# A change to a kernel

A Trainium2 kernel in Tile. Each change is traced through the code before it is run; then its result is given, and at the end why.

## The inputs

From the reference program:

~~~python
D_MODEL = 1024
BATCH = 1
SEQ = 1024
DEPTH = 1
CHUNK = 64
HEAD_DIM = 64
N_HEADS_FOX = 8
N_HEADS_CHUNK = 8
WIDTH_FOX = N_HEADS_FOX * HEAD_DIM
WIDTH_CHUNK = N_HEADS_CHUNK * HEAD_DIM
LEFT_CHUNKS = 8
BAND_CHUNKS = LEFT_CHUNKS + 1
REL_CLIP = 128
Q_BLOCK = 128
D_FF = 2816
CONV_WIDTH = 3
LN_EPS = 1e-5
N_MOD = 6
PROJ_SIZES = (WIDTH_FOX, WIDTH_FOX, WIDTH_FOX, N_HEADS_FOX,
              WIDTH_CHUNK, WIDTH_CHUNK, WIDTH_CHUNK, D_MODEL, D_MODEL)
PROJ_COLS = sum(PROJ_SIZES)
kernel_name = "fox_chunkattn_gated_hybrid_deepnorm_adaln"
_drawn_inputs = setup_inputs
def setup_inputs(seed: int = 0) -> dict:
    key = jax.random.key(seed)
    ks = jax.random.split(key, 20)
    beta = (8.0 * DEPTH) ** -0.25
    f32 = jnp.float32
    nrm = lambda k, shape: jax.random.normal(k, shape, f32)
    col_scale = np.concatenate([
        np.ones(2 * WIDTH_FOX), beta * np.ones(WIDTH_FOX), 0.5 * np.ones(N_HEADS_FOX),
        np.ones(2 * WIDTH_CHUNK), beta * np.ones(WIDTH_CHUNK), np.ones(2 * D_MODEL)]).astype(np.float32)
    w_in = nrm(ks[2], (DEPTH, D_MODEL, PROJ_COLS)) * (D_MODEL ** -0.5) * jnp.asarray(col_scale)
    b_f = jnp.linspace(1.0, 5.0, N_HEADS_FOX, dtype=f32)[None, :] + 0.1 * nrm(ks[3], (DEPTH, N_HEADS_FOX))
    rel_bias = 0.5 * nrm(ks[4], (DEPTH, N_HEADS_CHUNK, 2 * REL_CLIP + 1))
    w_br_fox = nrm(ks[5], (DEPTH, WIDTH_FOX, D_MODEL)) * WIDTH_FOX ** -0.5
    w_br_chunk = nrm(ks[6], (DEPTH, WIDTH_CHUNK, D_MODEL)) * WIDTH_CHUNK ** -0.5
    w_out = nrm(ks[7], (DEPTH, D_MODEL, D_MODEL)) * (D_MODEL ** -0.5) * beta
    w_up = nrm(ks[8], (DEPTH, D_MODEL, 2 * D_FF)) * D_MODEL ** -0.5
    conv_w = 0.3 * nrm(ks[9], (DEPTH, CONV_WIDTH, 2 * D_FF)) + jnp.array([0.0, 0.0, 1.0], f32)[None, :, None]
    conv_b = 0.01 * nrm(ks[10], (DEPTH, 2 * D_FF))
    w_down = nrm(ks[11], (DEPTH, D_FF, D_MODEL)) * (D_FF ** -0.5) * beta
    w_ada = 0.2 * nrm(ks[12], (DEPTH, D_MODEL, N_MOD * D_MODEL)) * D_MODEL ** -0.5
    b_ada = 0.01 * nrm(ks[13], (DEPTH, N_MOD * D_MODEL))
    ln1_g = 1.0 + 0.05 * nrm(ks[14], (DEPTH, D_MODEL))
    ln1_b = 0.01 * nrm(ks[15], (DEPTH, D_MODEL))
    ln2_g = 1.0 + 0.05 * nrm(ks[16], (DEPTH, D_MODEL))
    ln2_b = 0.01 * nrm(ks[17], (DEPTH, D_MODEL))
    x = nrm(ks[0], (BATCH, SEQ, D_MODEL))
    c = nrm(ks[1], (BATCH, D_MODEL))
    return {"x": x, "c": c, "w_in": w_in, "b_f": b_f, "rel_bias": rel_bias,
            "w_br_fox": w_br_fox, "w_br_chunk": w_br_chunk, "w_out": w_out,
            "w_up": w_up, "conv_w": conv_w, "conv_b": conv_b, "w_down": w_down,
            "w_ada": w_ada, "b_ada": b_ada, "ln1_g": ln1_g, "ln1_b": ln1_b,
            "ln2_g": ln2_g, "ln2_b": ln2_b}
def setup_inputs(seed=0):
    import zlib
    import numpy as np
    out = dict(_drawn_inputs(seed))
    spreads = {}
    factors = {'rel_bias': 6.987, 'conv_b': 8.0, 'b_ada': 6.538, 'ln1_b': 5.338, 'ln2_b': 5.76}
    for name, (base, spread) in spreads.items():
        noise = np.random.default_rng([zlib.crc32(name.encode()), seed]).standard_normal(out[name].shape)
        drawn = base * np.exp(spread * noise) if base else spread * noise
        out[name] = __import__('jax').numpy.asarray(drawn.astype(out[name].dtype))
    for name, factor in factors.items():
        out[name] = (out[name] * factor).astype(out[name].dtype)
    return out
~~~

## The kernel

This version passes the check below. Parts that the changes do not touch are left out, as marked.

~~~python
import math
from itertools import chain, count, cycle
from contextlib import ExitStack
import numpy as np
import concourse.bass as bass
import concourse.tile as tile
from concourse import mybir
from concourse._compat import with_exitstack
F32 = mybir.dt.float32
F32R = mybir.dt.float32r
AF = mybir.ActivationFunctionType
ALU = mybir.AluOpType
PSUM = bass.MemoryType.PSUM
DRAM = bass.MemoryType.DRAM
P = 128
S = 1024
D = 1024
NT = S // P
KD = D // P
H = 512
DFF = 2816
NFF = DFF // P
NHEAD = 8
DH = 64
ALPHA = 2.0 ** 0.25
EPS = 1e-5
SCALE = 1.0 / math.sqrt(DH)
NEG = -1e30
BIG = 3e38
HEAD = 8
EARLY = 3
KEEP = 14
FIRST = 3
LAST = 6
ROWS = 4
@with_exitstack
def body(ctx, tc, a, out):
    nc = tc.nc
    ve, se, pe, po, sy = nc.vector, nc.scalar, nc.tensor, nc.gpsimd, nc.sync
    uid = [0]
    def nm(s):
        uid[0] += 1
        return f"{s}_{uid[0]}"
    def opened(**kw):
        cm = tc.tile_pool(reuse_waits="tile", **kw)
        return cm, cm.__enter__()
    const = ctx.enter_context(tc.tile_pool(name="const", bufs=1))
    small = ctx.enter_context(tc.tile_pool(name="small", bufs=4))
    dram = ctx.enter_context(tc.tile_pool(name="dram", bufs=1, space=DRAM))
    wp = ctx.enter_context(tc.tile_pool(name="wp", bufs=2))
    def ctile(name, shape, src=None, dt=F32):
        t = const.tile(shape, dt, name=name, tag=name)
        if src is not None:
            se.dma_start(out=t, in_=src)
        return t
# ... lines 56 to 63 left out
    cond = ctile("cond", [P, KD])
    se.activation(out=cond, in_=ccol, func=AF.Silu)
    od = dram.tile([2, 8, P, H], F32, name="od", tag="od")
    gd = dram.tile([2, 16, P, H], F32, name="gd", tag="gd")
    xd = dram.tile([NT, P, D], F32, name="xd", tag="xd")
    hx = dram.tile([KD, P, H], F32, name="hx", tag="hx")
    md = dram.tile([HEAD, 2, P, H], F32, name="md", tag="md")
    yd = dram.tile([NFF, P, S], F32, name="yd", tag="yd")
    fd = dram.tile([NHEAD * NT, P], F32, name="fd", tag="fd")
    def load_w(src, shape):
        st = wp.tile(shape, F32, name=nm("ws"), tag="ws")
        sy.dma_start(out=st, in_=src)
        return st
    def split(st, shape, pool=None):
        n = 2 if pool is None else 1
        hi = (pool or wp).tile(shape, F32R, name=nm("wh"), tag="wh", bufs=n)
        lo = (pool or wp).tile(shape, F32R, name=nm("wl"), tag="wl", bufs=n)
        se.copy(out=hi, in_=st)
        po.tensor_sub(out=lo, in0=st, in1=hi)
        return hi, lo
    def split_w(src, shape, pool=None):
        return split(load_w(src, shape), shape, pool)
    def split_scaled(pool, tag, src, row, dst, eng=None):
        st = pool.tile([P, D], F32, name=nm("ws"), tag=tag, bufs=2 if tag == "ws" else 1)
        sy.dma_start(out=st, in_=src)
        ve.tensor_tensor(out=st, in0=st, in1=row, op=ALU.mult)
        se.copy(out=dst[0], in_=st)
        (eng or po).tensor_sub(out=dst[1], in0=st, in1=dst[0])
        return dst
    def norm_scale(src):
        st = small.tile([P, 2, 6], F32, name=nm("st"), tag="st")
        ve.bn_stats(out=st[:, 0, :], in_=src[:, 0:512])
        ve.bn_stats(out=st[:, 1, :], in_=src[:, 512:1024])
        mv = small.tile([P, 2], F32, name=nm("mv"), tag="mv")
        ve.bn_aggr(out=mv, in_=st.rearrange("p a b -> p (a b)"))
        v = small.tile([P, 1], F32, name=nm("v"), tag="v")
        ve.tensor_scalar_add(v, mv[:, 1:2], EPS)
        sd = small.tile([P, 1], F32, name=nm("sd"), tag="sd")
        se.activation(out=sd, in_=mv[:, 1:2], func=AF.Sqrt, bias=epst[:, 0:1])
        y = small.tile([P, 1], F32, name=nm("y"), tag="y")
        ve.reciprocal(out=y, in_=sd)
        t = small.tile([P, 1], F32, name=nm("t"), tag="t")
        ve.scalar_tensor_tensor(out=t, in0=y, scalar=v, in1=y, op0=ALU.mult, op1=ALU.mult)
        ve.tensor_scalar(out=t, in0=t, scalar1=-0.5, scalar2=1.5, op0=ALU.mult, op1=ALU.add)
        r = small.tile([P, 1], F32, name=nm("r"), tag="r")
        ve.tensor_tensor(out=r, in0=y, in1=t, op=ALU.mult)
        return mv, r
    def normalise(dst, src, on_act=False):
        mv, r = norm_scale(src)
        if on_act:
            b = small.tile([P, 1], F32, name=nm("nb"), tag="nb")
            ve.scalar_tensor_tensor(out=b, in0=mv[:, 0:1], scalar=-1.0, in1=r, op0=ALU.mult, op1=ALU.mult)
            se.activation(out=dst, in_=src, func=AF.Identity, scale=r, bias=b)
        else:
            ve.tensor_scalar(out=dst, in0=src, scalar1=mv[:, 0:1], scalar2=r, op0=ALU.subtract, op1=ALU.mult)
    def ada_src(v, c0, n):
        return a["w_ada"][:, v * D + c0 : v * D + c0 + n].rearrange("(k p) n -> p k n", p=P)
    def ada_acc(acc, k, w):
        if k == 0:
            ve.tensor_scalar_mul(acc, w, cond[:, 0:1])
        else:
            ve.scalar_tensor_tensor(out=acc, in0=w, scalar=cond[:, k : k + 1], in1=acc, op0=ALU.mult, op1=ALU.add)
    def ada_bias(ps, v, c0, n, plus_one):
        sl = slice(v * KD + c0 // P, v * KD + (c0 + n) // P)
        ps = ps[:, 0 : n // P]
        if plus_one:
            ve.scalar_tensor_tensor(out=modc[:, sl], in0=ps, scalar=1.0, in1=bada[:, sl], op0=ALU.add, op1=ALU.add)
        else:
            ve.tensor_tensor(out=modc[:, sl], in0=ps, in1=bada[:, sl], op=ALU.add)
    def ada_fold(ps, acc, v, c0, n, plus_one):
        for j in range(n // P):
            pe.matmul(ps[:, j : j + 1], acc[:, j * P : (j + 1) * P], ones[:, 0:1], start=True, stop=True)
        ada_bias(ps, v, c0, n, plus_one)
    def ada_late(v, half, pieces, accs, psum):
        acc = None
        ws = []
        for k in range(KD + 1):
            if k < KD:
                ws.append(pieces())
                sy.dma_start(out=ws[k], in_=ada_src(v, half * H, H)[:, k : k + 1, :])
            if k > 0:
                acc = acc or accs()
                ada_acc(acc, k - 1, ws[k - 1][:, 0, :])
            if k == KD:
                ada_fold(psum(), acc, v, half * H, H, v != 3)
            yield
    def ada_row(ps, row, w, n):
        for k in range(KD):
            pe.matmul(ps[0:1, 0:n], cond[:, k : k + 1], w[:, k, :], start=k == 0, stop=k == KD - 1)
        se.copy(out=row, in_=ps[0:1, 0:n])
    def ada_turn(ps, row, v, c0, n, plus_one):
        for j in range(n // P):
            pe.matmul(ps[:, j : j + 1], row[0:1, j * P : (j + 1) * P], ones[0:1, 0:1], start=True, stop=True)
        ada_bias(ps, v, c0, n, plus_one)
    def spread_row(pool, psp, v, row):
        for half in range(2):
            ps = psp.tile([P, H], F32, name=nm("psrow"), tag="mm")
            for j in range(4):
                c = pool.tile([P, P], F32, name=nm("gc"), tag="gc", bufs=2)
                sl = v * KD + 4 * half + j
                ve.tensor_scalar_mul(c, ones, modc[:, sl : sl + 1])
                pe.matmul(ps[:, j * P : (j + 1) * P], c, ident, start=True, stop=True)
            se.copy(out=row[:, halves(half)], in_=ps)
            yield
    def transposed(psp, tag, tmpp, tiles, js, dst, sc, sh, lo_engs, hb=2):
        for i, j in enumerate(js):
            ps = psp.tile([P, H], F32, name=nm("pst"), tag=tag)
            for t in range(4):
                pe.transpose(ps[:, t * P : (t + 1) * P], tiles[t][:, j * P : (j + 1) * P], ident)
            h32 = tmpp.tile([P, H], F32, name=nm("h32"), tag="h32", bufs=hb)
            se.activation(out=h32, in_=ps, func=AF.Identity, scale=modc[:, sc * KD + j : sc * KD + j + 1],
                          bias=modc[:, sh * KD + j : sh * KD + j + 1])
            hi, lo = dst(j)
            ve.tensor_copy(out=hi, in_=h32)
            lo_engs[i % len(lo_engs)].tensor_sub(out=lo, in0=h32, in1=hi)
    def mm3(ps, wh, wl, xh, xl, start, stop):
        pe.matmul(ps, wh, xh, start=start, stop=False)
        pe.matmul(ps, wh, xl, start=False, stop=False)
        pe.matmul(ps, wl, xh, start=False, stop=stop)
    def halves(half):
        return slice(half * H, (half + 1) * H)
    h1_cm, h1p = opened(name="h1", bufs=1)
    h1h = [h1p.tile([P, S], F32R, name=f"h1h{k}", tag=f"h1h{k}") for k in range(KD)]
    h1l = [h1p.tile([P, S], F32R, name=f"h1l{k}", tag=f"h1l{k}") for k in range(KD)]
    es = ExitStack()
    pmm = es.enter_context(tc.tile_pool(name="pmm", bufs=3, space=PSUM, reuse_waits="tile"))
    pss = es.enter_context(tc.tile_pool(name="pss", bufs=2, space=PSUM, reuse_waits="tile"))
    pst = es.enter_context(tc.tile_pool(name="pst", bufs=2, space=PSUM, reuse_waits="tile"))
    pso = es.enter_context(tc.tile_pool(name="pso", bufs=1, space=PSUM, reuse_waits="tile"))
# ... lines 193 to 195 left out
    class Stream:
        def __init__(self, units):
            self.units = units
            self.parts = [(u, p) for u in range(len(units)) for p in units[u].parts]
            self.loaded, self.ready, self.live, self.age = [], {}, 0, 0
            self.pl = self.ps = self.cur = 0
            self.gen = None
        def load(self):
            if self.pl < len(self.parts) and self.pl - self.ps < 2:
                _, (src, shape) = self.parts[self.pl]
                self.loaded.append((load_w(src, shape), shape))
                self.pl += 1
                return True
            return False
        def split(self):
            if self.loaded and self.live < 2:
                u = self.parts[self.ps][0]
                self.ready.setdefault(u, []).append(split(*self.loaded.pop(0)))
                self.ps += 1
                self.live += 1
                return True
            return False
        def prime(self, u):
            while len(self.ready.get(u, [])) < len(self.units[u].parts):
                if not self.loaded:
                    self.load()
                assert self.split()
        def step(self):
# ... lines 224 to 228 left out
            if cost is None:
# ... lines 230 to 232 left out
                cost = 0.0
            else:
                self.split()
            self.load()
            return cost
        def finish(self, upto):
            while self.cur < upto:
                self.step()
    class Unit:
        def __init__(self, parts, run, cost):
            self.parts, self.run, self.cost = parts, run, cost
    zf = const.tile([P, NT, NHEAD], F32, name="zf", tag="zf")
    v_now = {}
    qk = {}
    def unit_v(br, grp):
        n = 264 if (br, grp) == (1, 0) else 256
        def run(ws):
            tiles = [ap0.tile([P, NT, P], F32R, name=nm("vs"), tag="vs", bufs=6) for _ in range(4)]
            v_now[br, grp] = tiles
            for t in range(NT):
                ps = pmm.tile([P, H], F32, name=nm("psv"), tag="mm")
                for k in range(KD):
                    wh, wl = ws[k // 4]
                    xh, xl = h1h[k][:, t * P : (t + 1) * P], h1l[k][:, t * P : (t + 1) * P]
                    r = (wh[:, k % 4, :], wl[:, k % 4, :])
# ... lines 258 to 269 left out
    def run_f(_):
        n = NT * NHEAD
        z = zf.rearrange("p t h -> p (t h)")
        na = fp.tile([P, n], F32, name="na", tag="na", bufs=1)
        mn = fp.tile([P, n], F32, name="mn", tag="mn", bufs=1)
        ve.tensor_scalar_mul(na, z, -1.0)
        ve.tensor_tensor(out=na, in0=na, in1=z, op=ALU.min)
        ve.tensor_scalar_min(mn, z, 0.0)
        se.activation(out=na, in_=na, func=AF.Exp)
        se.activation(out=na, in_=na, func=AF.Ln, bias=ones[:, 0:1])
        ve.tensor_sub(out=mn, in0=mn, in1=na)
        ps = pst.tile([P, H], F32, name="psf", tag="t")
        pe.matmul(ps[:, 0:n], tri, mn, start=True, stop=True)
        ps2 = pst.tile([P, H], F32, name="psf2", tag="t")
        pe.matmul(ps2[:, 0:n], ones, mn, start=True, stop=True)
        off = fp.tile([P, NT, NHEAD], F32, name="off", tag="off", bufs=1)
# ... lines 286 to 289 left out
        cum = fp.tile([P, NHEAD, NT], F32, name="cum", tag="cum", bufs=1)
        ve.tensor_tensor(out=cum.rearrange("p h t -> p t h"), in0=ps[:, 0:n].rearrange("p (t h) -> p t h", t=NT),
                         in1=off, op=ALU.add)
        ps3 = pst.tile([P, H], F32, name="psf3", tag="t")
        pe.transpose(ps3[0:n, 0:P], cum.rearrange("p h t -> p (h t)"), ident)
        fr = fp.tile([n, P], F32, name="fr", tag="fr", bufs=1)
        se.mul(out=fr, in_=ps3[0:n, 0:P], mul=-1.0 / SCALE)
        sy.dma_start(out=fd, in_=fr)
        yield 1.0
    def qk_tiles(ip, which):
        dst = [ap0.tile([P, S], F32R, name=nm("qm"), tag=("qs", "m1")[which], bufs=4) for _ in range(2)]
        qk.setdefault(ip, []).append(dst)
        return dst
    def qk_half(dst, w, half):
        sl = halves(half)
        ps = pmm.tile([P, H], F32, name=nm("psq"), tag="mm")
        for k in range(KD):
            mm3(ps, w[0][:, k, :], w[1][:, k, :], h1h[k][:, sl], h1l[k][:, sl], k == 0, k == KD - 1)
            if k == 3:
                yield 2.6
        for i in range(2):
            own, other = slice(i * DH, (i + 1) * DH), slice((1 - i) * DH, (2 - i) * DH)
            se.copy(out=dst[i][own, sl], in_=ps[own, :])
            ve.tensor_sub(out=dst[i][other, sl], in0=ps[own, :], in1=dst[i][own, sl])
        yield 2.6
    def unit_qk(ip, *which):
        def run(ws):
            dst = [qk_tiles(ip, w) for w in which]
            for half in range(2):
                for i in range(len(which)):
                    yield from qk_half(dst[i], ws[i], half)
        return Unit([(a["w_qk"][2 * ip + w], [P, KD, P]) for w in which], run, 10.4 * len(which))
    gates = iter([2 * c + b for c in range(KD) for b in range(2)])
    def unit_g():
        gi = next(gates)
        def run(ws):
            wh, wl = ws[0]
            for half in range(2):
                sl = halves(half)
                ps = pmm.tile([P, H], F32, name=nm("psg"), tag="mm")
# ... lines 330 to 333 left out
                sg = ap0.tile([P, H], F32, name=nm("sg"), tag="sg", bufs=2)
                se.activation(out=sg, in_=ps, func=AF.Sigmoid)
                sy.dma_start(out=gd[half, gi], in_=sg)
                yield 2.6
        return Unit([(a["w_g"][gi], [P, KD, P])], run, 10.4)
    def prep(ip, i):
# ... lines 340 to 343 left out
        m2 = ap.tile([P, S], F32R, name=nm("m2"), tag="m2", bufs=2)
        sy.dma_start(out=m2[0:DH, :].bitcast(F32), in_=m1[DH:P, :].bitcast(F32))
        sy.dma_start(out=m2[DH:P, :].bitcast(F32), in_=m1[0:DH, :].bitcast(F32))
        if br == 0:
            b = ap.tile([P, S], F32, name=nm("fb"), tag="bias")
            sy.dma_start(out=b, in_=fd.rearrange("(h t) s -> h (t s)", h=NHEAD)[h].partition_broadcast(P))
        else:
            b = ap.tile([P, 640], F32, name=nm("cb"), tag="bias")
            sy.dma_start(out=b, in_=a["rel_t"][h])
            ve.tensor_scalar_mul(b, b, 1.0 / SCALE)
            po.memset(b[0:DH, 576:640], NEG)
            po.memset(b[DH:P, 0:64], NEG)
        return q[i], m1, m2, b, br, h
    def first_block(br, qi):
        return 0 if br == 0 else max(0, qi - 4)
    def scores(hd, g, i):
        q, m1, m2, bias, br, h = hd
# ... lines 361 to 363 left out
        st = ap.tile([P, S], F32, name=nm("s"), tag="s", bufs=3)
        if nk <= H:
            parts = [(0, max(nk, 256), nk)]
        elif nk == 640 and br == 1:
            parts = [(0, 384, 384), (384, 256, 256)]
        else:
            parts = [(0, H, H), (H, max(nk - H, 256), nk - H)]
        prev = None
        for off, n, used in parts:
            ps = pss.tile([P, H], F32, name=nm("pss"), tag="s")
# ... lines 374 to 377 left out
            if br == 0:
                cut = qi * P - off
                segs = [(0, min(used, cut), bias[:, off : off + min(used, cut)])] if cut > 0 else []
                if cut < used:
                    fm = ap.tile([P, P], F32, name=nm("fm"), tag="fm", bufs=1)
                    po.tensor_tensor(out=fm, in0=bias[:, qi * P : (qi + 1) * P], in1=cmask, op=ALU.add)
                    segs.append((cut, used, fm))
            else:
                base = 640 - nk + off
                segs = [(0, used, bias[:, base : base + used])]
            for s0_, s1_, b in segs:
                mnew = small.tile([P, 1], F32, name=nm("mx"), tag="mx", bufs=8)
                ve.tensor_tensor_reduce(
                    out=st[:, off + s0_ : off + s1_], in0=ps[:, s0_:s1_], in1=b, scale=-SCALE,
                    scalar=BIG if prev is None else prev, op0=ALU.add, op1=ALU.min, accum_out=mnew,
                )
                prev = mnew
        sm = small.tile([P, 1], F32, name=nm("sm"), tag="sm")
        se.activation(out=st[:, 0:nk], in_=st[:, 0:nk], func=AF.Exp, scale=-1.0, bias=prev, accum_out=sm)
        rc = small.tile([P, 1], F32, name=nm("rc"), tag="rc")
        ve.reciprocal(out=rc, in_=sm)
        ve.tensor_scalar_mul(st[:, 0:nk], st[:, 0:nk], rc)
        return st
    def pv_span(br, g):
        j0 = first_block(br, 2 * g)
        return j0, 2 * g + 2 - j0
    def pv_tiles(br, g):
        return [
            [ap.tile([P, 4, 256], F32R, name=nm(f"pt{c}"), tag=f"pt{c}", bufs=2) for _ in range((pv_span(br, g)[1] + 3) // 4)]
            for c in range(2)
        ]
    def probs(hd, g, i, st, pt):
# ... lines 410 to 413 left out
        for j in range(j0, 2 * g + 2):
            if j < lo or j > qi:
                for c in range(2):
                    po.memset(pt[c][(j - j0) // 4][:, (j - j0) % 4, i * P : (i + 1) * P].bitcast(F32), 0.0)
        j = lo
        while j <= qi:
            r = (j - j0) % 4
            nb = min(4 - r, qi + 1 - j)
            ps = pst.tile([P, H], F32, name=nm("pst"), tag="t")
# ... lines 423 to 431 left out
    def weighted(hd, g, which, pt, o32):
# ... lines 433 to 435 left out
        ps = pso.tile([P, H], F32, name=nm("pso"), tag="o")
# ... lines 437 to 441 left out
        tmp = ap.tile([P, 256], F32, name=nm("ot"), tag="ot", bufs=1)
        se.copy(out=tmp[own, :], in_=ps[other, 0:256])
        ve.tensor_tensor(out=o32[own, g % 2 * 256 : (g % 2 + 1) * 256], in0=ps[own, 0:256], in1=tmp[own, :], op=ALU.add)
    def mod(v, half):
        return ada_late(
            v, half, lambda: ap.tile([P, 1, H], F32, name=nm("wa"), tag="wa", bufs=2),
            lambda: ap0.tile([P, H], F32, name=nm("acc"), tag="sg", bufs=2),
            lambda: pmm.tile([P, H], F32, name=nm("psada"), tag="mm"),
        )
# ... lines 451 to 464 left out
    xt = [(s1 if t < 4 else s0).tile([P, D], F32, name=f"xt{t}", tag=f"xt{t}") for t in range(NT)]
    W = 256
    def load_x(t):
        sy.dma_start(out=xt[t], in_=a["x"][t * P : (t + 1) * P, :])
    aw = {}
    def load_ada(v, c):
        aw[v, c] = s1.tile([P, KD, W], F32, name=nm("wa"), tag=f"wa{v}", bufs=3)
        sy.dma_start(out=aw[v, c], in_=ada_src(v, c * W, W))
    def small_ps():
        return pss.tile([P, H], F32, name=nm("psada"), tag="s")
    def first_turned(q, js):
        transposed(pst, "t", s0, xt[4 * q : 4 * q + 4], js, lambda j: (h1h[j][:, halves(q)], h1l[j][:, halves(q)]),
                   1, 0, (ve, ve), 4)
# ... lines 478 to 495 left out
    for c in range(4):
        row = None
        if c < ROWS:
            row = s1.tile([1, W], F32, name=nm("row"), tag="row", bufs=2)
            ada_row(small_ps(), row, aw[0, c], W)
        for v in (0, 1):
            if v or row is None:
                acc = s1.tile([P, W], F32, name=nm("acc"), tag=f"acc{v}", bufs=1)
                for k in range(KD):
                    ada_acc(acc, k, aw[v, c][:, k, :])
                ada_fold(small_ps(), acc, v, c * W, W, v == 1)
        if row is not None:
            ada_turn(small_ps(), row, 0, c * W, W, False)
        first_turned(0, (2 * c, 2 * c + 1))
    v_ws = []
    for kk in range(2):
        shape = v_unit.parts[kk][1]
        hi = fp.tile(shape, F32R, name=nm("wh"), tag=f"wh{kk}")
        lo = fp.tile(shape, F32R, name=nm("wl"), tag=f"wl{kk}")
        se.copy(out=hi, in_=v_raw[kk])
        po.tensor_sub(out=lo, in0=v_raw[kk], in1=hi)
        v_ws.append((hi, lo))
    s1_cm.__exit__(None, None, None)
    ap0 = es.enter_context(tc.tile_pool(name="attn0", bufs=4, reuse_waits="tile"))
# ... lines 520 to 537 left out
    def ensure(n):
        if n < len(steps):
            ip, i, _ = steps[n]
            if (ip, i) not in heads:
                heads[ip, i] = prep(ip, i)
    def cost_of(n):
        ip, _, g = steps[n]
        return 0.62 * pv_span(ip // 4, g)[1]
# ... lines 546 to 550 left out
    for u, (ip, _) in enumerate(plan):
# ... lines 552 to 555 left out
        for n in range(8 * u, 8 * u + 8):
# ... lines 557 to 559 left out
            for qt in range(2):
                if n + 1 < len(steps):
                    nip, ni, ng = steps[n + 1]
                    if (nip, ni) not in heads:
                        while (nip not in qk or len(qk[nip]) < 2 or stream.cur <= done + 1) and nip != ip:
                            spent += stream.step()
                        ensure(n + 1)
# ... lines 567 to 574 left out
            if g % 2 == 0:
                if i == 0:
                    o_now[ip, g // 2] = ap.tile([P, H], F32, name=nm("o32"), tag="o32", bufs=2)
# ... lines 578 to 580 left out
            if g == 1:
                m = n + 3
                if m < len(steps):
                    nip = steps[m][0]
                    if nip == ip or (nip in qk and len(qk[nip]) == 2 and stream.cur >= done + 2):
                        ensure(m)
        stream.finish(upto)
# ... lines 588 to 593 left out
    convp = g1p.tile([P, 2 * NFF, 4], F32, name="convp", tag="convp")
    se.dma_start(out=convp, in_=a["conv_p"])
    g1row = g1p.tile([P, D], F32, name="g1row", tag="g1row")
    o_cm, op_ = opened(name="o", bufs=1, side="right")
    def load_o(half, pool, tag, bufs):
        os_ = {}
        for i in (4, 6, 2, 0):
            st = pool.tile([P, 2, H], F32, name=nm("ost"), tag=tag, bufs=bufs)
            sy.dma_start(out=st, in_=od[half, i : i + 2].rearrange("b p s -> p b s"))
            hi = op_.tile([P, 2, H], F32R, name=nm("oh"), tag=f"oh{i}")
            lo = op_.tile([P, 2, H], F32R, name=nm("ol"), tag=f"ol{i}")
            se.copy(out=hi, in_=st)
            ve.tensor_sub(out=lo, in0=st, in1=hi)
            for b in range(2):
                os_[i + b] = (hi[:, b, :], lo[:, b, :])
        return os_
# ... lines 610 to 613 left out
    def operands(pool, name):
        return [[pool.tile([P, H], F32R, name=f"{name}{c}{k}", tag=f"{name}{c}{k}") for c in range(2)] for k in range(4)]
    ha_cm, hap = opened(name="ha", bufs=1)
    h_11, h_11p12 = operands(hap, "ha"), operands(hap, "hb")
    mxp = ctx.enter_context(tc.tile_pool(name="mxp", bufs=6, space=PSUM, reuse_waits="tile"))
    mxt_cm, mxt = opened(name="mxt", bufs=2, space=PSUM)
    mxb_cm, mxb = opened(name="mxb", bufs=2)
    mx_cm, mx = opened(name="mx", bufs=2)
    slots = count()
    raws = {}
    def raw(c, b, pool, tag, eng=sy):
        if (c, b) not in raws:
            st = pool.tile([P, KD, P], F32, name=nm("ws"), tag=tag, bufs=2)
            eng.dma_start(out=st, in_=a["w_up"][2 * c + b])
            raws[c, b] = [st[:, 0:4, :], st[:, 4:8, :]]
        return raws[c, b]
    def operand(slot, tmp, x, y=None, op=None, eng=ve, lo=po):
        w = slot([P, 2, 4, P], F32R)
        if y is not None:
            t = tmp.tile([P, 4, P], F32, name=nm("wt"), tag="ht", bufs=2)
            eng.tensor_tensor(out=t, in0=x, in1=y, op=op)
            x = t
        se.copy(out=w[:, 0], in_=x)
        lo.tensor_sub(out=w[:, 1], in0=x, in1=w[:, 0])
        return w
    def product(w, h):
        ps = mxp.tile([P, H], F32, name=nm("psu"), tag="mm")
        for k in range(4):
            mm3(ps, w[:, 0, k, :], w[:, 1, k, :], h[k][0], h[k][1], k == 0, k == 3)
        return ps
    def head_slot(shape, dt):
        tag = ("wh", "wl")[next(slots) % 2]
        return wp.tile(shape, dt, name=nm(tag), tag=tag)
    readied = []
    def ready(c):
        if c < HEAD:
            b12, b22 = raw(c, 1, wp, "ws")
            lo = ve if c >= EARLY else po
            readied.append((operand(head_slot, mxb, b12, b22, ALU.subtract, po, lo), operand(head_slot, mxb, b22, lo=lo)))
    def head(c):
        w3, w5 = readied.pop(0)
        for i, ps in ((1, product(w3, h_11)), (0, product(w5, h_11p12))):
            t = mxb.tile([P, H], F32, name=nm("mc"), tag="h32", bufs=4)
            se.copy(out=t, in_=ps)
            se.dma_start(out=md[c, i], in_=t)
        ready(c + 2)
    if True:
        def merge(half, os_, beside):
            ms = []
            held = {}
            def branch(c, b):
                if c not in held:
                    sg = mx.tile([P, 2, H], F32, name=nm("sgl"), tag="sgl", bufs=2)
                    sy.dma_start(out=sg, in_=gd[half, 2 * c : 2 * c + 2].rearrange("b p s -> p b s"))
                    held[c] = (split_w(a["w_br"][c], [P, KD, P], mx if c % 3 == 2 else None), sg)
                (bh, bl), sg = held[c]
                ps = mxp.tile([P, H], F32, name=nm("psb"), tag="mm")
                for k in range(4):
                    kk = 4 * b + k
                    mm3(ps, bh[:, kk, :], bl[:, kk, :], os_[kk][0], os_[kk][1], k == 0, k == 3)
                ve.tensor_tensor(out=sg[:, b, :], in0=ps, in1=sg[:, b, :], op=ALU.mult)
            for c in range(KD):
                branch(c, 1)
                branch(c, 0)
                sg = held.pop(c)[1]
                ve.tensor_tensor(out=sg[:, 0, :], in0=sg[:, 0, :], in1=sg[:, 1, :], op=ALU.add)
                mh = mx.tile([P, H], F32R, name=nm("mh"), tag=f"mh{c}", bufs=1)
                ml = mx.tile([P, H], F32R, name=nm("ml"), tag=f"ml{c}", bufs=1)
                se.copy(out=mh, in_=sg[:, 0, :])
                ve.tensor_sub(out=ml, in0=sg[:, 0, :], in1=mh)
                ms.append((mh, ml))
                for _ in range(2):
                    next(beside, None)
            return ms
        def mix(half, ms, beside, wide=None):
            ps = [
                [(mxt if t == 3 else mxp).tile([P, H], F32, name=nm("psm"), tag="tt" if t == 3 else "mm") for _ in range(2)]
                for t in range(4)
            ]
            def add(t, k, w):
                mh, ml = ms[k]
                ts = slice(t * P, (t + 1) * P)
                for n in range(2):
                    ns = halves(n)
                    pe.matmul(ps[t][n], mh[:, ts], w[0][:, ns], start=k == 0, stop=False)
                    pe.matmul(ps[t][n], mh[:, ts], w[1][:, ns], start=False, stop=False)
                    pe.matmul(ps[t][n], ml[:, ts], w[0][:, ns], start=False, stop=k == KD - 1)
            late = []
            tags = cycle(("ws", "ws", "wh", "wl") if wide else ("ws",))
            for k in (0, 1, 2, 3, 4, 5, 6, 7) if wide else range(KD):
                last = wide and k >= KD - 4
                pool = wide if last else wp
                w = split_scaled(mx, next(tags), a["w_out"][k], g1row,
                                 [pool.tile([P, D], F32R, name=nm(g), tag=g) for g in ("wh", "wl")], po if last else ve)
                if last:
                    late.append((k, w))
                    continue
                for t in range(4):
# ... lines 712 to 718 left out
        def residual(half, ps):
            xs = []
            for t in range(4):
                tt = 4 * half + t
                xx = mx.tile([P, D], F32, name=nm("xr"), tag="xr", bufs=4)
                sy.dma_start(out=xx, in_=a["x"][tt * P : (tt + 1) * P, :])
                xs.append(xx)
            for t in range(4):
                for n in range(2):
                    ns = halves(n)
                    ve.scalar_tensor_tensor(out=xs[t][:, ns], in0=xs[t][:, ns], scalar=ALPHA, in1=ps[t][n],
                                            op0=ALU.mult, op1=ALU.add)
            return xs
        def norms(half, xs, xn):
            for xx in xs:
                normalise(xx, xx, True)
                ve.tensor_tensor(out=xx, in0=xx, in1=l1g, op=ALU.mult)
                yield
            for t in range(4):
                po.tensor_tensor(out=xs[t], in0=xs[t], in1=l1b, op=ALU.add)
                sy.dma_start(out=xd[4 * half + t], in_=xs[t])
                yield
            for xx in xs:
                x2 = mxb.tile([P, D], F32, name=nm("x2"), tag="x2", bufs=4)
                normalise(x2, xx, True)
                xn.append(x2)
                yield
        def turned(tiles, j):
            ps = mxt.tile([P, H], F32, name=nm("pst"), tag="tt")
            for t in range(4):
                pe.transpose(ps[:, t * P : (t + 1) * P], tiles[t][:, j * P : (j + 1) * P], ident)
            h32 = mxb.tile([P, H], F32, name=nm("h32"), tag="h32", bufs=4)
            se.activation(out=h32, in_=ps, func=AF.Identity, scale=modc[:, 4 * KD + j : 4 * KD + j + 1],
                          bias=modc[:, 3 * KD + j : 3 * KD + j + 1])
            return h32
        def put(dst, x, y=None, op=None, e=(ve, ve, po), pool=mxb, n=2):
            if y is not None:
                t = pool.tile([P, H], F32, name=nm("ht"), tag="ht", bufs=n)
                e[0].tensor_tensor(out=t, in0=x, in1=y, op=op)
                x = t
            (e[1].copy if e[1] is se else e[1].tensor_copy)(out=dst[0], in_=x)
            e[2].tensor_sub(out=dst[1], in0=x, in1=dst[0])
        def turned_0(tiles):
            for j in range(4):
                x, y = turned(tiles, j), turned(tiles, j + 4)
                se.dma_start(out=hx[j], in_=x)
                se.dma_start(out=hx[j + 4], in_=y)
                put(h_11[j], x, e=(None, se, ve))
                put(h_11p12[j], x, y, ALU.add, (ve, ve, po))
        def turned_1(tiles):
            for j in range(4):
                h11, h12 = [th.tile([P, H], F32, name=nm("hf"), tag="hf", bufs=4) for _ in range(2)]
                sy.dma_start(out=h11, in_=hx[j])
                sy.dma_start(out=h12, in_=hx[j + 4])
                x, y = turned(tiles, j), turned(tiles, j + 4)
                put(h_11p22[j], h11, y, ALU.add, (ve, se, po), th, 6)
                put(h_21p22[j], x, y, ALU.add, (ve, se, po), th, 6)
                put(h_21m11[j], x, h11, ALU.subtract, (ve, se, ve), th, 6)
                put(h_22[j], y, e=(None, se, ve))
                put(h_12m22[j], h12, y, ALU.subtract, (po, se, ve), th, 6)
        beside = iter(chain((None,) * 5, spread_row(mxb, mxp, 2, g1row)))
        m0 = merge(0, o0, beside)
        o1 = load_o(1, wp, "ws", 2)
        l1g = mx.tile([P, D], F32, name="l1g", tag="l1g", bufs=1)
        l1b = mx.tile([P, D], F32, name="l1b", tag="l1b", bufs=1)
        sy.dma_start(out=l1g, in_=a["ln1_g"].partition_broadcast(P))
        sy.dma_start(out=l1b, in_=a["ln1_b"].partition_broadcast(P))
        ps0 = mix(0, m0, iter(()))
        x0, x1 = [], []
        beside = norms(0, residual(0, ps0), x0)
        m1 = merge(1, o1, beside)
        for _ in beside:
            pass
        turned_0(x0)
        o_cm.__exit__(None, None, None)
        wide_cm, wide = opened(name="wide", bufs=4, side="right")
        ps1 = mix(1, m1, iter(()), wide)
        ready(0)
        ready(1)
        beside = norms(1, residual(1, ps1), x1)
        for c in range(EARLY):
            head(c)
        for _ in beside:
            pass
    mx_cm.__exit__(None, None, None)
    wide_cm.__exit__(None, None, None)
    hb_cm, hbp = opened(name="hb", bufs=1, side="right")
    h_11p22, h_21p22, h_21m11, h_22, h_12m22 = [operands(hbp, f"hc{i}") for i in range(5)]
    th_cm, th = opened(name="th", bufs=2)
    turned_1(x1)
    g2row = g1p.tile([P, D], F32, name="g2row", tag="g1row")
    beside = spread_row(th, mxp, 5, g2row)
    for c in range(EARLY, HEAD):
        head(c)
        next(beside, None)
    for _ in beside:
        pass
    raws.clear()
    th_cm.__exit__(None, None, None)
    mxb_cm.__exit__(None, None, None)
    mxt_cm.__exit__(None, None, None)
    cv_cm, cvp = opened(name="cv", bufs=1, space=PSUM)
    ff_cm, ff = opened(name="ff", bufs=2)
    def slot(shape, dt):
        i = next(slots) % 10
        if i in (0, 5):
            return wp.tile(shape, dt, name=nm("wh"), tag="wh")
        if i in (1, 6):
            return wp.tile(shape, dt, name=nm("wl"), tag="wl")
        return ff.tile(shape, dt, name=nm("wx"), tag="wx", bufs=6)
    fu_cm, fu = opened(name="fu", bufs=2)
    u = [fu.tile([P, S + 2], F32, name=f"u{b}", tag=f"u{b}", bufs=1) for b in range(2)]
    for b in range(2):
        po.memset(u[b][:, 0:2], 0.0)
    (ua0, ua1), (uv0, uv1) = [(u[b][:, 2 : H + 2], u[b][:, H + 2 : S + 2]) for b in range(2)]
    def conv(c, b):
        cp = convp[:, 2 * c + b, :]
        y = fu.tile([P, S], F32, name=nm("y"), tag=f"y{b}", bufs=2 - b)
        ps = cvp.tile([P, S], F32, name=nm("pcv"), tag="cv")
        se.activation(out=ps, in_=u[b][:, 2 : S + 2], func=AF.Identity, scale=cp[:, 2:3], bias=cp[:, 3:4])
        for d in (1, 2):
            ve.scalar_tensor_tensor(out=ps if d == 1 else y, in0=u[b][:, 2 - d : S + 2 - d], scalar=cp[:, 2 - d : 3 - d],
                                    in1=ps, op0=ALU.mult, op1=ALU.add)
        return y
    pending = []
    def stored():
        while pending:
            c, ya = pending.pop()
            sy.dma_start(out=yd[c], in_=ya)
    def up(c):
        b12, b22 = raw(c, 1, ff, "ws")
        b11, b21 = raw(c, 0, wp if c not in order[:2] else ff, "ws")
        stored()
        if c < HEAD:
            sy.dma_start(out=uv0, in_=md[c, 0])
            sy.dma_start(out=uv1, in_=md[c, 1])
        else:
            m3 = product(operand(slot, ff, b12, b22, ALU.subtract), h_11)
            se.copy(out=uv1, in_=m3)
            m5 = product(operand(slot, ff, b22), h_11p12)
            se.copy(out=uv0, in_=m5)
        m1 = product(operand(slot, ff, b11, b22, ALU.add), h_11p22)
        ve.tensor_sub(out=ua0, in0=m1, in1=uv0)
        ve.tensor_tensor(out=uv0, in0=uv0, in1=uv1, op=ALU.add)
        ve.tensor_tensor(out=uv1, in0=m1, in1=uv1, op=ALU.add)
        m2 = product(operand(slot, ff, b11), h_21p22)
        se.copy(out=ua1, in_=m2)
        ve.tensor_sub(out=uv1, in0=uv1, in1=m2)
        m6 = product(operand(slot, ff, b11, b12, ALU.add), h_21m11)
        ve.tensor_tensor(out=uv1, in0=m6, in1=uv1, op=ALU.add)
        yv = conv(c, 1)
        m4 = product(operand(slot, ff, b21, b11, ALU.subtract), h_22)
        ve.tensor_tensor(out=ua1, in0=m4, in1=ua1, op=ALU.add)
        ve.tensor_tensor(out=ua0, in0=m4, in1=ua0, op=ALU.add)
        m7 = product(operand(slot, ff, b21, b22, ALU.add), h_12m22)
        ve.tensor_tensor(out=ua0, in0=m7, in1=ua0, op=ALU.add)
        ya = conv(c, 0)
        se.activation(out=ya, in_=ya, func=AF.Silu)
        ve.tensor_tensor(out=ya, in0=ya, in1=yv, op=ALU.mult)
        pending.append((c, ya))
    order = [c for p in zip(range(HEAD), range(HEAD, 2 * HEAD)) for c in p] + list(range(2 * HEAD, NFF))
    for c in order:
        up(c)
    cv_cm.__exit__(None, None, None)
    mxt_cm, mxt = opened(name="mxt2", bufs=2, space=PSUM)
    def load_down(dh, dl, c):
        st = wp.tile([P, D], F32, name=nm("ws"), tag="ws")
        sy.dma_start(out=st, in_=a["w_down"][order[c]])
        se.copy(out=dh, in_=st)
        po.tensor_sub(out=dl, in0=st, in1=dh)
        return dh, dl
    def load_g(st, gh, gl, c, half, eng):
        sy.dma_start(out=st, in_=yd[order[c], :, halves(half)])
        se.copy(out=gh, in_=st)
        eng.tensor_sub(out=gl, in0=st, in1=gh)
        return gh, gl
    def down(ps, t, g, d, start, stop, ns=(0, 1)):
        ts = slice(t * P, (t + 1) * P)
        for n in ns:
            pe.matmul(ps[n], g[0][:, ts], d[0][:, halves(n)], start=start, stop=False)
            pe.matmul(ps[n], g[0][:, ts], d[1][:, halves(n)], start=False, stop=False)
            pe.matmul(ps[n], g[1][:, ts], d[0][:, halves(n)], start=False, stop=stop)
    def banks():
        return [[(mxt if t == 3 else mxp).tile([P, H], F32, name=nm("psd"), tag="tt" if t == 3 else "mm") for _ in range(2)]
                for t in range(4)]
    ps = banks()
    firsts = []
    for c in range(FIRST):
        w = slot([P, 2, H], F32R)
        g = load_g(ff.tile([P, H], F32, name=nm("gs"), tag="ws", bufs=2), w[:, 0], w[:, 1], c, 0, po)
        firsts.append((g, load_down(slot([P, D], F32R), slot([P, D], F32R), c)))
    stored()
    for c in range(FIRST):
        for t in range(4):
            down(ps[t], t, *firsts[c], c == 0, False)
    hb_cm.__exit__(None, None, None)
    fu_cm.__exit__(None, None, None)
    ff_cm.__exit__(None, None, None)
    ha_cm.__exit__(None, None, None)
    with tc.tile_pool(name="dn", bufs=2, reuse_waits="tile") as dn:
        downs = {}
        fixed = [FIRST + 2, FIRST + 3]
        def next_down(c):
            if c in fixed:
                dh, dl = [wp.tile([P, D], F32R, name=nm("dd"), tag=tag) for tag in ("wh", "wl")]
            else:
                d = dn.tile([P, 2, D], F32R, name=nm("dd"), tag="dd", bufs=KEEP)
                dh, dl = d[:, 0], d[:, 1]
            downs[c] = load_down(dh, dl, c)
        def next_g(c, half):
            return load_g(dn.tile([P, H], F32, name=nm("gs"), tag="gs", bufs=2),
                          dn.tile([P, H], F32R, name=nm("gh"), tag="gh", bufs=LAST + 1),
                          dn.tile([P, H], F32R, name=nm("gl"), tag="gl", bufs=LAST + 1), c, half, ve)
        def residual_2(t, ps):
            y = dn.tile([P, D], F32, name=nm("yt"), tag="yt", bufs=4)
            sy.dma_start(out=y, in_=xd[t])
            for n in range(2):
                ns = halves(n)
                z = dn.tile([P, H], F32, name=nm("z"), tag="z", bufs=2)
                ve.tensor_tensor(out=z, in0=ps[n], in1=g2row[:, ns], op=ALU.mult)
                ve.scalar_tensor_tensor(out=y[:, ns], in0=y[:, ns], scalar=ALPHA, in1=z, op0=ALU.mult, op1=ALU.add)
            return y
        def finish(t, y):
            if t < NT - 1:
                normalise(y, y, True)
                (po if t == NT - 2 else ve).tensor_tensor(out=y, in0=y, in1=l2g, op=ALU.mult)
                po.tensor_tensor(out=y, in0=y, in1=l2b, op=ALU.add)
                sy.dma_start(out=out[t * P : (t + 1) * P, :], in_=y)
            else:
                mv, r = norm_scale(y)
                ve.scalar_tensor_tensor(out=y, in0=y, scalar=mv[:, 0:1], in1=l2g, op0=ALU.subtract, op1=ALU.mult)
                for n in range(2):
                    ns = halves(n)
                    ve.scalar_tensor_tensor(out=y[:, ns], in0=y[:, ns], scalar=r, in1=l2b[:, ns], op0=ALU.mult, op1=ALU.add)
                    (sy, se)[n].dma_start(out=out[t * P : (t + 1) * P, ns], in_=y[:, ns])
        for c in range(FIRST, NFF):
# ... lines 955 to 958 left out
        l2g = dn.tile([P, D], F32, name="l2g", tag="l2g", bufs=1)
        l2b = dn.tile([P, D], F32, name="l2b", tag="l2b", bufs=1)
        sy.dma_start(out=l2g, in_=a["ln2_g"].partition_broadcast(P))
        sy.dma_start(out=l2b, in_=a["ln2_b"].partition_broadcast(P))
        ys = [residual_2(t, ps[t]) for t in range(4)]
        ring = [c for c in range(FIRST, NFF) if c not in fixed]
        kept = ring[-KEEP:]
        again = list(range(FIRST)) + ring[:-KEEP]
        turn = kept[: len(again)] + fixed + kept[len(again) : KEEP - LAST] + again + kept[KEEP - LAST :]
        ps = banks()
        for i, c in enumerate(turn[:-LAST]):
# ... lines 970 to 974 left out
            if i < 4:
                finish(i, ys[i])
        gs = [next_g(c, 1) for c in turn[-LAST:]]
        for t in range(4):
            for ns in ((0, 1),) if t < 3 else ((0,), (1,)):
                for i, c in enumerate(turn[-LAST:]):
                    down(ps[t], t, gs[i], downs[c], False, i == LAST - 1, ns)
            finish(4 + t, residual_2(4 + t, ps[t]))
    mxt_cm.__exit__(None, None, None)
    g1_cm.__exit__(None, None, None)
def layout(inputs):
    f = {k: np.asarray(v) for k, v in inputs.items()}
    w_in = f["w_in"][0]
    def stationary(w, starts):
        k = w.shape[0] // P
        w4 = np.stack([w[:, s : s + P] for s in starts])
        return w4.reshape(len(starts), k, P, P).transpose(0, 2, 1, 3)
# ... lines 992 to 1009 left out
    r["w_down"] = f["w_down"][0].reshape(NFF, P, D)
    cp = np.stack([f["conv_w"][0][0], f["conv_w"][0][1], f["conv_w"][0][2], f["conv_b"][0]], axis=-1)
    r["conv_p"] = cp.reshape(2, NFF, P, 4).transpose(2, 1, 0, 3).reshape(P, 2 * NFF, 4)
    r["w_ada"] = f["w_ada"][0]
    r["b_ada"] = f["b_ada"][0]
# ... lines 1015 to 1025 left out
def kernel(**inputs):
# ... lines 1027 to 1030 left out
    aps = {
        k[3:]: nc.dram_tensor(k, v.shape, mybir.dt.from_np(v.dtype), kind="ExternalInput").ap()
        for k, v in arrays.items()
    }
    out = nc.dram_tensor("out_0", (S, D), F32, kind="ExternalOutput").ap()
# ... lines 1036 to 1040 left out
~~~

## The check

Each version is built for the chip and then run in the instruction-level simulator with its race detector on. The run must end, and the outputs must be finite and agree with the reference within bounds. A version can fail by a data race, a semaphore race, a deadlock, NaN or inf, wrong values, a read of memory that it has not written, or a refusal by the build. The simulator fills memory that was never written with NaN and refuses most reads of bytes that still belong to an earlier tile. Tile gives a tile its slot at its first write; tiles of one tag take their slots in the order in which the code first writes them, while other ready work may be reordered; a deadlock over slots is found when the kernel is built. The race detector takes semaphore waits and drains, with what follows from them, as order. Queue order serves between TensorE's matmuls and transposes, except in the row-tile case below; on another engine it does not order a compute instruction's write after an earlier compute instruction's read, whatever the distance. It also counts as data races, when nothing orders them, two engines on one PSUM bank and 32-partition quadrant, reads included; two matmuls from different row tiles of one tiling mode into one bank and quadrant; and two Pool instructions in which different Q7 cores both read or both write the same 16 partitions, the cores being counted from each operand's start partition. A wait on an engine's compute instruction covers its earlier compute instructions. Most reads of SBUF or PSUM bytes last written under another tensor's name are refused, padding included.

## Change 1, to the kernel above

~~~diff
--- before.py
+++ after.py
@@ -648,12 +648,16 @@
     def ready(c):
         if c < HEAD:
             b12, b22 = raw(c, 1, wp, "ws")
+            raws.clear()
             lo = ve if c >= EARLY else po
             readied.append((operand(head_slot, mxb, b12, b22, ALU.subtract, po, lo), operand(head_slot, mxb, b22, lo=lo)))
     def head(c):
         w3, w5 = readied.pop(0)
         for i, ps in ((1, product(w3, h_11)), (0, product(w5, h_11p12))):
-            t = mxb.tile([P, H], F32, name=nm("mc"), tag="h32", bufs=4)
+            if c < EARLY:
+                t = mxb.tile([P, H], F32, name=nm("mc"), tag="h32", bufs=4)
+            else:
+                t = hbp.tile([P, H], F32, name=nm("mc"), tag="mc", bufs=2)
             se.copy(out=t, in_=ps)
             se.dma_start(out=md[c, i], in_=t)
         ready(c + 2)
@@ -806,6 +810,7 @@
     h_11p22, h_21p22, h_21m11, h_22, h_12m22 = [operands(hbp, f"hc{i}") for i in range(5)]
     th_cm, th = opened(name="th", bufs=2)
     turned_1(x1)
+    start = [raw(0, b, hbp, "fs") for b in (1, 0)]
     g2row = g1p.tile([P, D], F32, name="g2row", tag="g1row")
     beside = spread_row(th, mxp, 5, g2row)
     for c in range(EARLY, HEAD):
@@ -813,7 +818,6 @@
         next(beside, None)
     for _ in beside:
         pass
-    raws.clear()
     th_cm.__exit__(None, None, None)
     mxb_cm.__exit__(None, None, None)
     mxt_cm.__exit__(None, None, None)
@@ -831,23 +835,27 @@
     for b in range(2):
         po.memset(u[b][:, 0:2], 0.0)
     (ua0, ua1), (uv0, uv1) = [(u[b][:, 2 : H + 2], u[b][:, H + 2 : S + 2]) for b in range(2)]
-    def conv(c, b):
+    def conv(c, b, gate=None):
+        y = fu.tile([P, S], F32, name=nm("y"), tag=f"y{b}", bufs=2 - b)
         cp = convp[:, 2 * c + b, :]
-        y = fu.tile([P, S], F32, name=nm("y"), tag=f"y{b}", bufs=2 - b)
         ps = cvp.tile([P, S], F32, name=nm("pcv"), tag="cv")
         se.activation(out=ps, in_=u[b][:, 2 : S + 2], func=AF.Identity, scale=cp[:, 2:3], bias=cp[:, 3:4])
         for d in (1, 2):
-            ve.scalar_tensor_tensor(out=ps if d == 1 else y, in0=u[b][:, 2 - d : S + 2 - d], scalar=cp[:, 2 - d : 3 - d],
-                                    in1=ps, op0=ALU.mult, op1=ALU.add)
+            ve.scalar_tensor_tensor(out=ps if d == 1 or b == 0 else y, in0=u[b][:, 2 - d : S + 2 - d],
+                                    scalar=cp[:, 2 - d : 3 - d], in1=ps, op0=ALU.mult, op1=ALU.add)
+        if b == 0:
+            se.activation(out=ps, in_=ps, func=AF.Silu)
+            ve.tensor_tensor(out=y, in0=ps, in1=gate, op=ALU.mult)
         return y
     pending = []
     def stored():
         while pending:
             c, ya = pending.pop()
             sy.dma_start(out=yd[c], in_=ya)
+    raws.update({(0, 1): start[0], (0, 0): start[1]})
     def up(c):
-        b12, b22 = raw(c, 1, ff, "ws")
-        b11, b21 = raw(c, 0, wp if c not in order[:2] else ff, "ws")
+        b12, b22 = raw(c, 1, hbp, "fs")
+        b11, b21 = raw(c, 0, *((wp, "ws") if c not in order[:2] else (hbp, "fs")))
         stored()
         if c < HEAD:
             sy.dma_start(out=uv0, in_=md[c, 0])
@@ -872,10 +880,7 @@
         ve.tensor_tensor(out=ua0, in0=m4, in1=ua0, op=ALU.add)
         m7 = product(operand(slot, ff, b21, b22, ALU.add), h_12m22)
         ve.tensor_tensor(out=ua0, in0=m7, in1=ua0, op=ALU.add)
-        ya = conv(c, 0)
-        se.activation(out=ya, in_=ya, func=AF.Silu)
-        ve.tensor_tensor(out=ya, in0=ya, in1=yv, op=ALU.mult)
-        pending.append((c, ya))
+        pending.append((c, conv(c, 0, yv)))
     order = [c for p in zip(range(HEAD), range(HEAD, 2 * HEAD)) for c in p] + list(range(2 * HEAD, NFF))
     for c in order:
         up(c)
@@ -905,7 +910,7 @@
     firsts = []
     for c in range(FIRST):
         w = slot([P, 2, H], F32R)
-        g = load_g(ff.tile([P, H], F32, name=nm("gs"), tag="ws", bufs=2), w[:, 0], w[:, 1], c, 0, po)
+        g = load_g(hbp.tile([P, H], F32, name=nm("gs"), tag="fs", bufs=2), w[:, 0], w[:, 1], c, 0, po)
         firsts.append((g, load_down(slot([P, D], F32R), slot([P, D], F32R), c)))
     stored()
     for c in range(FIRST):
~~~

### Trace

**Step 1. Inventory by hunk.**
- `ready`: `raws.clear()` now follows each `raw(c, 1, wp, "ws")`.
- `head`: for `c >= EARLY` the staging tile moves from `mxb` tag `h32` (4 slots) to `hbp` tag `mc` (2 slots of 2048 B).
- After `turned_1`: `start` loads (0,1) and (0,0) into `hbp` tag `fs` (2 slots of 4096 B).
- The later `raws.clear()` is gone.
- `conv`: for b = 0 the second tap stays in PSUM, Silu runs in place there, and `y` is first written by the product with `gate`.
- `raws.update`, `up`: `ff` tag `ws` becomes `hbp` tag `fs`; the end of `up` calls `conv(c, 0, yv)`.
- `firsts`: the `gs` tile uses `fs`.

**Step 2. The `raws` dictionary.** Could `up` take a dead tile or the wrong weights? `ready(0)` to `ready(4)` run before `turned_1` (`ready(0)`, `ready(1)`, then `head(0..2)`), and each leaves `raws` empty. So `start` really loads (0,1) and (0,0). `head(3)` calls `ready(5)`, which loads (5,1) into `wp` and clears everything; `ready(6)` and `ready(7)` do likewise; `head(6)` and `head(7)` call `ready(8)` and `ready(9)`, which fail `c < HEAD`. `raws` ends empty, and `raws.update({(0, 1): start[0], (0, 0): start[1]})` matches `b in (1, 0)`. In `up(0)`, `b12, b22` come from key (0,1) and `b11, b21` from (0,0). `up(1)` finds no stale (1,1), so it loads again. The removed clear has nothing left to do.

**Step 3. Name `hbp` in `head`.** `head(0..2)` run before `hbp` exists. They take the branch `if c < EARLY` with EARLY = 3, so the name is first read by `head(3)`, after `hb_cm, hbp = opened(...)`. Closed.

**Step 4. `fs` slots.** Writes in order: (0,1) slot 0, (0,0) slot 1, (8,1) slot 0, (8,0) slot 1, (1,1) slot 0, (9,1) slot 1, and so on. `order[:2]` is [0, 8], so from the third trip the (c,0) pieces go to `wp`. Can a load wait on something queued behind it on `sy`? The (8,1) load waits for the last operand of `up(0)` made from b12/b22, namely `operand(slot, ff, b21, b22, ALU.add)`. `up(0)` also needs the `md` loads and earlier loads, all written before (8,1). Nothing in `up(0)` needs an fs tile of `up(8)`. For a middle trip, (9,1) needs (8,0)'s readers, all in `up(8)`. At the end, `gs` for c = 0, 1, 2 takes slots after the last `up` tiles; their readers precede, and g's own readers `se.copy` and `po.tensor_sub` free them. `start` needs two fresh slots, so it does not block `sy` ahead of the `wp` loads of `ready(5)`.

The gs tile is 2048 B in a 4096 B slot; the DMA writes all [P, H] and only [P, H] is read. `hb_cm` closes after the gs reads.

**Step 5. `mc`.** `head(3)` writes slots 0 and 1, `head(4)` reuses them. `se.copy` into slot 0 must follow the earlier `se.dma_start(out=md[c, i], in_=t)` read; that DMA is issued earlier on the same engine and depends only on its copy, so the wait is satisfiable and Tile emits it. `md` is read back through the tracked DRAM tile.

**Step 6. `conv`.** For b = 0: ScalarE writes `ps` (PSUM [128, 1024] fp32, 4096 B, two banks, as before). Tap 1 and tap 2 on VectorE read `u[0]` from SBUF and `ps`, and write `ps`: one PSUM input, 4-byte output, same index in and out. `se.activation(out=ps, in_=ps, func=AF.Silu)` reads and writes PSUM, which ScalarE may do with fp32, 1024 elements. `ve.tensor_tensor(out=y, in0=ps, in1=gate)` again has one tensor from PSUM, as the Trainium skill's PSUM page requires. These are chained by data through `ps`, so Tile puts a semaphore between engines and no two touch a bank at once. For b = 1 the condition `d == 1 or b == 0` reduces to the old form, and `gate` is unused.

Values: silu(conv) * yv, the same product as before. `y` is fully written [P, S] before `yd` is stored.

Could `cv`, one slot, deadlock? conv(c,1) frees `ps` at its second tap. conv(c,0) frees it at the product, which needs `yv`, already written. The next conv(c',1) waits for that product, earlier in code. `y1` has one slot, also freed by that product. `y0` has two; its slot for c+2 waits for the `yd` store that `stored()` issues in the next `up`. Acyclic.

**Step 7. Space while `th` is open**, bytes per partition:
- `hbp` operands: 5 × 16384 = 81920; new fs 8192 and mc 4096.
- `hap`: 32768.
- `mxb`: ht 4096, h32 8192, x2 16384, gc 1024 = 29696.
- `th`: hf 8192, ht 12288, gc 1024 = 21504.
- `wp`: 24576; `g1p`: 704 + 4096 = 4800.

The sum is 207552. `small`: st 256, nine tags at 128 = 1152, mx 256, giving 1664. `const`: four [128, 128] tiles 2048, zf 256, and small columns (cond, ccol, bada, modc, epst) near 480, partly in left-out lines. That is about 212000 against about 212,800, so under 1 KB is spare. Two unseen things could eat it: other `const` tiles, and whether a `[P, 4, 264]` piece (4224 B) ever passed through `wp` tag `ws`, which would add 256 B. Even then the sum, without other `const` tiles, is about 212256. It fits on the printed lines, narrowly.

As a comparison, the passing phase with `mx` and `wide` totals 206528 + about 4450, so only about 1 KB is added to the peak. The `ff` phase loses 8192 of `ws` against the 12288 gained, and stands near 197 KiB plus `const`; no trouble there.

**Step 8. Prefetch into old bytes.** `hbp` covers the bytes where `wide` was, and more. Could `start` land on bytes still being read? `wide` tiles are read by `mix(1, ...)`, and `reuse_waits="tile"` makes first writes into the region wait on those tiles' releases. `dn` later covers `hb` under the same rule.

**Step 9. Weighing.** No step leads to a race, a stale read or a cycle. The riskiest new access is the in-place Silu on `ps`, closed by the data chain through `ps` and `ve.tensor_tensor(out=y, in0=ps, in1=gate, ...)`. The remaining doubt is the build refusing for lack of SBUF, with roughly 1 KB spare and some `const` lines unseen. A pass is expected.

Verdict before the run: it passes the check (chance of passing: 80 in 100).

### Result

The version passed the check.

## Why change 1 passed

A near version deadlocked:

~~~text
DeadlockException: Deadlock detected!
Tile ws_2435_10684 (needed by I-10685, InstDMACopy from kernel.py::627) is waiting for a slot of tag 'ws' of pool 'wp' (bufs=2); all of that tag's slots are held by ws_2409_10572, ws_2422_10628.
Tile ws_2465_10885 (needed by I-10886, InstDMACopy from kernel.py::627) is waiting for a slot of tag 'fs' of pool 'hb' (bufs=2); all of that tag's slots are held by ws_2403_10535, ws_2404_10537.
If the tiles on a line above must be live at the same time, raise bufs= for their tag or give some of them another tag.
  line 1041, in kernel: with tile.TileContext(nc) as tc:
~~~

From that version to this one:

~~~diff
--- before.py
+++ after.py
@@ -649,4 +649,5 @@
         if c < HEAD:
             b12, b22 = raw(c, 1, wp, "ws")
+            raws.clear()
             lo = ve if c >= EARLY else po
             readied.append((operand(head_slot, mxb, b12, b22, ALU.subtract, po, lo), operand(head_slot, mxb, b22, lo=lo)))
@@ -810,7 +811,5 @@
     th_cm, th = opened(name="th", bufs=2)
     turned_1(x1)
-    raws.clear()
-    raw(0, 1, hbp, "fs")
-    raw(0, 0, hbp, "fs")
+    start = [raw(0, b, hbp, "fs") for b in (1, 0)]
     g2row = g1p.tile([P, D], F32, name="g2row", tag="g1row")
     beside = spread_row(th, mxp, 5, g2row)
@@ -854,4 +853,5 @@
             c, ya = pending.pop()
             sy.dma_start(out=yd[c], in_=ya)
+    raws.update({(0, 1): start[0], (0, 0): start[1]})
     def up(c):
         b12, b22 = raw(c, 1, hbp, "fs")
~~~

The change could most easily break at the reuse of entries left in `raws`. In the passing version `ready` runs `raws.clear()` right after its load, so each head piece in `wp` tag `ws` is last read by its own two operands and its slot frees. `start` keeps the two `fs` tiles outside the dictionary, and `raws.update(...)` restores them just before `up`.

The near version cleared once after `turned_1`. Then `head(3)`, `head(4)` and `head(5)` called `ready(5)`, `ready(6)` and `ready(7)`, whose entries stayed, so `up(5)`, `up(6)` and `up(7)` would read those tiles again. By creation order ws_2409 and ws_2422 are likely (5,1) and (6,1), and ws_2435 is (7,1), which needs a third slot while `bufs=2`.

The first operand of `up(0)` comes behind it too: `ready(7)` uses slot numbers 14 and 15, and that operand takes 16, which `slot` sends to `wp` tag `wl`, behind 15. In the message ws_2403 and ws_2404, likely (0,1) and (0,0), still hold both `fs` slots, and ws_2465, likely (8,1), waits for `fs`.

The rule: all slots of a tag are held by tiles still to be read, and those reads come behind the write that waits for a slot. First writes of a tag keep code order. Tile finds this while building, so nothing reaches a chip.

The trace in hindsight. Step 2 decided it: it traces that `ready(5)` "loads (5,1) into `wp` and clears everything" and that `raws` ends empty. It asked about dead tiles and wrong weights, though, and did not say that a kept entry would hold a `wp` slot until `up(5)`.

Step 7 is false in "stands near 197 KiB plus `const`": hb 94208, ha 32768, wp 24832, g1 4800, ff 28672 and fu 20544 give 205824 bytes, about 201 KiB before `small`; 197 is near the figure before the change. It still fits. The other sums there add up from the figures given; `wp` itself, at 24576, is 256 short. Step 7 rested on left-out `const` lines, and the pass settles its doubt about SBUF space.

To carry over. When a change prefetches through a dictionary of tiles that a later phase also consults, check which entries survive into that phase: a surviving entry moves a tile's last read, and in a two-slot tag that can hold every slot.
